# A change to a kernel

A Trainium2 kernel in Tile. Each change is traced through the code before it is run; then its result is given, and at the end why.

## The inputs

From the reference program:

~~~python
D_MODEL = 1024
BATCH = 1
SEQ = 512
DEPTH = 2
GRID_W = 64
CTX_LEN = 256
N_MOD = 9
FFN_HIDDEN = 2816
NORM_EPS = 1e-6
ROPE_THETA = 10000.0
Q_BLOCK = 128
DIFF_HEADS = 4
DIFF_HD = 64
MLA_HEADS = 4
MLA_Q_RANK = 256
MLA_KV_RANK = 128
MLA_NOPE = 128
MLA_ROPE = 64
MLA_V = 128
MLA_SCALE = (MLA_NOPE + MLA_ROPE) ** -0.5
SSD_HEADS = 16
SSD_HD = 64
SSD_INNER = SSD_HEADS * SSD_HD
SSD_GROUPS = 4
SSD_STATE = 128
SSD_CONV = 5
SSD_CHUNK = 128
NA_HEADS = 8
NA_HD = 64
NA_WIN_R = 8
NA_WIN_C = 16
DIFF_W = DIFF_HEADS * 2 * DIFF_HD
MLA_OUT = MLA_HEADS * MLA_V
AB_SIZES = (DIFF_W, DIFF_W, DIFF_W, MLA_Q_RANK, MLA_KV_RANK, MLA_ROPE)
IN_AB = DIFF_W * 3 + MLA_Q_RANK + MLA_KV_RANK + MLA_ROPE
MIX_AB = DIFF_W + MLA_OUT
SSD_CONV_CH = SSD_INNER + 2 * SSD_GROUPS * SSD_STATE
NA_W = NA_HEADS * NA_HD
CD_SIZES = (SSD_INNER, SSD_CONV_CH, 2 * SSD_HEADS, NA_W, NA_W, NA_W)
IN_CD = SSD_INNER + SSD_CONV_CH + 2 * SSD_HEADS + 3 * NA_W
MIX_CD = SSD_INNER + NA_W
~~~

The reference program's inputs, by name, type and shape:

~~~text
x: float32 [1, 512, 1024]
c: float32 [1, 1024]
ctx: float32 [1, 256, 1024]
c_ctx: float32 [1024]
w_mod: float32 [2, 1024, 9216]
b_mod: float32 [2, 9216]
g_ffn1: float32 [2, 1024]
w_ffn1_in: float32 [2, 1024, 5632]
w_ffn1_out: float32 [2, 2816, 1024]
g_mix: float32 [2, 1024]
g_ffn2: float32 [2, 1024]
w_ffn2_in: float32 [2, 1024, 5632]
w_ffn2_out: float32 [2, 2816, 1024]
ab_w_in: float32 [1, 1024, 1984]
ab_lam_q1: float32 [1, 64]
ab_lam_k1: float32 [1, 64]
ab_lam_q2: float32 [1, 64]
ab_lam_k2: float32 [1, 64]
ab_g_subln: float32 [1, 128]
ab_g_q: float32 [1, 256]
ab_w_uq: float32 [1, 256, 768]
ab_g_kv: float32 [1, 128]
ab_w_ukv: float32 [1, 128, 1024]
ab_w_out: float32 [1, 1024, 1024]
cd_w_in: float32 [1, 1024, 4640]
cd_conv_w: float32 [1, 5, 2048]
cd_conv_b: float32 [1, 2048]
cd_dt_bias: float32 [1, 2, 16]
cd_a_log: float32 [1, 2, 16]
cd_d_skip: float32 [1, 2, 16]
cd_g_norm: float32 [1, 1024]
cd_rpb: float32 [1, 8, 15, 31]
cd_w_out: float32 [1, 1536, 1024]
g_final: float32 [1024]
~~~

## The kernel

This version passes the check below. Parts that the changes do not touch are left out, as marked.

~~~python
import math
from contextlib import ExitStack
import numpy as np
import concourse.bass as bass
import concourse.tile as tile
from concourse import mybir
F32 = mybir.dt.float32
F32R = mybir.dt.float32r
BF16 = mybir.dt.bfloat16
AF = mybir.ActivationFunctionType
ALU = mybir.AluOpType
AX = mybir.AxisListType
P = 128
D = 1024
KD = D // P
NX = 512
NC = 256
T = NX + NC
FF = 2816
NFT = FF // P
EPS = 1e-6
GRID_W = 64
SLOT = 776
NU = 38
STREAMS = ((0, 0, NX), (1, NX, NC))
FINE = ((0, 0, 256), (0, 256, 256), (1, NX, NC))
def fine(streams):
    return FINE if len(streams) == 2 else FINE[:2]
class Acc:
    def __init__(self, parts):
        self.parts = parts
    def at(self, m, c0, n):
        for (p0, ap) in self.parts:
            if p0 <= c0 and c0 + n <= p0 + ap.shape[-1]:
                return ap[:m, c0 - p0:c0 - p0 + n]
        raise AssertionError
    def pieces(self, total):
        out = []
        for (p0, ap) in self.parts:
            n = min(ap.shape[-1], total - p0)
            if n > 0:
                out.append((p0, n, ap[:, :n]))
        return out
MLA_SCALE = 192.0 ** -0.5
LAMBDA_INIT = 0.8 - 0.6 * math.exp(0.0)
ROT = [(i + 16) % 32 for i in range(32)]
CONST_COLS = 128 + 256 + 2 + 128
class Hybrid:
    def __init__(self, es, tc, a):
        self.tc, self.nc, self.a = tc, tc.nc, a
        pool = lambda n, b, **k: es.enter_context(tc.tile_pool(name=n, bufs=b, **k))
        self.pc = pool("cst", 1)
        self.pwr = pool("wr", 4)
        self.pwh = pool("wh", 3)
        self.pe = pool("e", 2)
        self.pu = pool("u", NU)
        self.psm = pool("sm", 6)
        self.pps = pool("ps", 2, space=bass.MemoryType.PSUM)
        self.ppb = pool("pb", 4, space=bass.MemoryType.PSUM)
        self.pd = pool("dr", 1, space=bass.MemoryType.DRAM)
        self.bg = []
    def u(self, n=T, dt=F32, name="u"):
        t = self.pu.tile([P, SLOT], dt, tag="u", name=name)
        return t[:, :n]
    def sm(self, n, name, bufs=None, dt=F32):
        k = {} if bufs is None else {"bufs": bufs}
        return self.psm.tile([P, n], dt, tag=f"sm_{name}", name=name, **k)
    def ps(self, name="ps"):
        return self.pps.tile([P, 1024], F32, tag="ps", name=name)
    def pb(self, name="pb"):
        return self.ppb.tile([P, 512], F32, tag="pb", name=name)
    def wraw(self, src):
        n = src.shape[-1]
        r = self.pwr.tile([P, 1024], F32, tag="wr", name="wraw")[:, :n]
        self.nc.sync.dma_start(r, src)
        return r
    def wload(self, src, pool=False):
        nc = self.nc
        n = src.shape[-1]
        r = self.wraw(src)
        H = self.pwh.tile([P, 1024], F32R, tag="wH", name="wH")[:, :n]
        L = self.pwh.tile([P, 1024], F32R, tag="wL", name="wL")[:, :n]
        nc.scalar.copy(H, r)
        (nc.gpsimd if pool else nc.vector).tensor_tensor(L, r, H.bitcast(F32), ALU.subtract)
        return H, L
    def mm3(self, out, l, r, start, stop):
        mm = self.nc.tensor.matmul
        mm(out, l[0], r[0], start=start, stop=False)
        mm(out, l[0], r[1], start=False, stop=False)
        mm(out, l[1], r[0], start=False, stop=stop)
    def acc2(self, name):
        return Acc([(0, self.ps(name))])
    def acc2b(self, name):
        return Acc([(0, self.pb(name)), (NX, self.pb(name))])
    def accs(self, n, name):
        return [self.acc2(name) if i < 2 else self.acc2b(name) for i in range(n)]
    def proj(self, blocks, streams, rhs, nk):
        for (s, c0, n) in streams:
            for k in range(nk):
                for acc, (WH, WL), w0, wk, m in blocks:
                    lo = w0 + wk * k
                    self.mm3(acc.at(m, c0, n), (WH[:, lo:lo + m], WL[:, lo:lo + m]),
                             (rhs[0][k][:, c0:c0 + n], rhs[1][k][:, c0:c0 + n]), k == 0, k == nk - 1)
    def split(self, src, H, L, pool=False):
        nc = self.nc
        nc.scalar.copy(H, src)
        (nc.gpsimd if pool else nc.vector).tensor_tensor(L, src, H.bitcast(F32), ALU.subtract)
    def evac_split(self, src, H, L, scale=None):
        nc = self.nc
        if scale is None:
            nc.scalar.copy(H, src)
            nc.vector.tensor_tensor(L, src, H.bitcast(F32), ALU.subtract)
        else:
            nc.scalar.activation(H, src, AF.Identity, scale=scale)
            nc.vector.scalar_tensor_tensor(L, src, scale, H.bitcast(F32), ALU.mult, ALU.subtract)
    def tick(self, n):
        for _ in range(n):
            if self.bg:
                self.bg.pop(0)()
    def pipeline(self, items):
        active = []
        def step():
            for g in list(reversed(active)):
                try:
                    next(g)
                except StopIteration:
                    active.remove(g)
        for it in items:
            if callable(it):
                it()
            else:
                active.append(it)
                step()
        while active:
            step()
    def load(self):
        nc, a = self.nc, self.a
        c = self.pc
        self.cst = c.tile([P, CONST_COLS], F32, name="cst")
        nc.scalar.dma_start(self.cst, a["consts"])
        self.ident = self.cst[:, 0:128]
        self.tri2 = self.cst[:, 128:384]
        self.sel = self.cst[:, 384:386]
        self.ones = self.cst[:, 386:514]
        self.x = c.tile([P, KD, T], F32, name="x")
        self.bmod = c.tile([P, 2, 9, KD], F32, name="bmod")
        nc.scalar.dma_start(self.bmod, a["bmod"])
        self.gcol = c.tile([P, 7, KD], F32, name="gcol")
        nc.scalar.dma_start(self.gcol, a["gcol"])
        self.neghalf = c.tile([P, 8], F32, name="neghalf")
        nc.gpsimd.memset(self.neghalf, -0.5)
        self.mod = [c.tile([P, 9, KD, 2], F32, name=f"mod{l}") for l in range(2)]
        self.gsc = c.tile([P, 6, KD, 2], F32, name="gsc")
        self.half = c.tile([P, 4, KD, 2], F32, name="half")
    def load_x(self):
        for k in range(KD):
            self.nc.sync.dma_start(self.x[:, k], self.a["xT"][:, k])
    def silu_c(self):
        nc, a = self.nc, self.a
        cc = self.sm(KD * 2, "ccol", 1)
        nc.scalar.dma_start(cc, a["ccol"])
        self.sc = self.pc.tile([P, KD, 32], F32, name="sc")
        nc.gpsimd.memset(self.sc, 0.0)
        nc.scalar.activation(self.sc[:, :, 0:2], cc.rearrange("p (k s) -> p k s", s=2), AF.Silu)
    def silu_rows(self):
        nc, a = self.nc, self.a
        self.cb = []
        for s in range(2):
            row = []
            for h in range(2):
                t = self.u(512, name="cb")
                nc.scalar.dma_start(t, a["crow"][s:s + 1, h * 512:(h + 1) * 512].to_broadcast((P, 512)))
                nc.scalar.activation(t, t, AF.Silu)
                row.append(t)
            self.cb.append(row)
    def mod_first(self, dt):
        nc = self.nc
        acc = self.pb("modacc")
        for hf in range(2):
            r = self.wraw(self.a["wmodA"][dt][:, hf * 1024:(hf + 1) * 1024])
            for i in range(4):
                nc.tensor.matmul(acc[32 * i:32 * i + 32, 0:256], self.sc[:, hf * 4 + i, :], r[:, i * 256:(i + 1) * 256],
                                 start=hf == 0, stop=hf == 1, tile_position=(0, 32 * i))
        s = self.u(256, name="modrow")
        nc.vector.tensor_copy(s, acc[:, 0:256])
        cp = self.pb("modcol")
        for j in range(2):
            nc.tensor.matmul(cp[:, 2 * j:2 * j + 2], s[:, j * 128:(j + 1) * 128], self.sel, start=True, stop=True)
        for j in range(2):
            nc.vector.tensor_scalar(self.mod[0][:, j, dt], cp[:, 2 * j:2 * j + 2], self.bmod[:, 0, j, dt:dt + 1], None, ALU.add)
        self.gscale(0, 0, dt)
    def gscale(self, l, which, dt=None):
        sl = slice(0, KD) if dt is None else slice(dt, dt + 1)
        n = sl.stop - sl.start
        gi = which * 2 + l
        ns = 1 if l == 1 and which == 2 else 2
        self.nc.vector.scalar_tensor_tensor(
            self.gsc[:, gi, sl, :ns], self.mod[l][:, 3 * which + 1, sl, :ns], 1.0,
            self.gcol[:, gi, sl].unsqueeze(2).to_broadcast([P, n, ns]), ALU.add, ALU.mult)
    def half_scale(self, l, which):
        i = l * 2 + which
        ns = 1 if l == 1 and which == 1 else 2
        self.nc.vector.tensor_scalar(self.half[:, i, :, :ns], self.mod[l][:, 2 + 6 * which, :, :ns], 0.5, None, ALU.mult)
    def mod_block(self, l, j, dt, streams):
        nc = self.nc
        src = self.a["wmodT0"][j - 2, dt] if l == 0 else self.a["wmodT1"][j, dt]
        r = self.wraw(src)
        acc = self.sm(4, "modp", 4)
        for s in streams:
            for h in range(2):
                junk = self.u(512, name="junk")
                nc.vector.scalar_tensor_tensor(junk, r[:, h * 512:(h + 1) * 512], 1.0, self.cb[s][h],
                                               ALU.mult, ALU.mult, accum_out=acc[:, 2 * s + h:2 * s + h + 1])
        for s in streams:
            nc.vector.scalar_tensor_tensor(self.mod[l][:, j, dt, s:s + 1], acc[:, 2 * s:2 * s + 1],
                                           self.bmod[:, l, j, dt:dt + 1], acc[:, 2 * s + 1:2 * s + 2], ALU.add, ALU.add)
    def queue_mods(self, l, js):
        self.silu_rows()
        both = lambda j: l == 0 or j < 5
        for j in js:
            for dt in range(KD):
                self.bg.append(lambda l=l, j=j, dt=dt: self.mod_block(l, j, dt, (0, 1) if both(j) else (0,)))
            if j % 3 == 1:
                self.bg.append(lambda l=l, j=j: self.gscale(l, j // 3))
            elif j in (2, 8):
                self.bg.append(lambda l=l, j=j: self.half_scale(l, j // 6))
    def rstd(self, srcs, c0, n, count, eps):
        nc = self.nc
        nt = n // P
        ss = self.pb("ss")
        last = len(srcs) - 1
        for i, src in enumerate(srcs):
            for t in range(nt):
                nc.tensor.matmul(ss[:, 2 * t:2 * t + 2], src[:, c0 + t * P:c0 + (t + 1) * P], self.ones[:, 0:2],
                                 start=i == 0 and (t == 0 or last == 0), stop=i == last and (t == nt - 1 or last == 0))
        v = self.sm(8, "v")[:, :nt]
        nc.vector.tensor_scalar(v, ss[:, 0:2 * nt].rearrange("p (t two) -> p t two", two=2)[:, :, 0],
                                1.0 / count, eps, ALU.mult, ALU.add)
        r = self.sm(8, "r")[:, :nt]
        nc.gpsimd.tensor_tensor(r, v, self.neghalf[:, :nt], ALU.pow)
        return r
    def spread(self, r, n):
        bc = self.pb("bc") if n <= 512 else self.ps("bc")
        for t in range(n // P):
            self.nc.tensor.matmul(bc[:, t * P:(t + 1) * P], r[:, t:t + 1].to_broadcast([P, P]), self.ident, start=True, stop=True)
        return bc[:, :n]
    def norm_begin(self):
        self.acc = self.u(T, name="acc")
        self.sql = self.u(T, name="sql")
    def norm_add(self, k, c0, n):
        nc = self.nc
        x, sl = self.x[:, k, c0:c0 + n], slice(c0, c0 + n)
        if k == 0:
            nc.scalar.activation(self.acc[:, sl], x, AF.Square)
        elif k == KD - 1:
            nc.scalar.activation(self.sql[:, sl], x, AF.Square)
        else:
            sq = self.u(n, name="sq")
            nc.scalar.activation(sq, x, AF.Square)
            nc.vector.tensor_tensor(self.acc[:, sl], self.acc[:, sl], sq, ALU.add)
    def norm_finish(self, l, which, streams, pre=None):
        nc = self.nc
        self.hH = [self.u(T, F32R, "hH") for _ in range(KD)]
        self.hL = [self.u(T, F32R, "hL") for _ in range(KD)]
        gidx, shift_j = 2 * which + l, 3 * which
        for ci, (s, c0, n) in enumerate(fine(streams)):
            bc = self.spread(self.rstd((self.acc, self.sql), c0, n, D, EPS), n)
            late = []
            for k in range(KD):
                if pre is not None and ci == 0:
                    pre(k)
                t = self.u(n, name="nt")
                nc.vector.tensor_tensor(t, self.x[:, k, c0:c0 + n], bc, ALU.mult)
                nc.vector.tensor_scalar(t, t, self.gsc[:, gidx, k, s:s + 1], self.mod[l][:, shift_j, k, s:s + 1], ALU.mult, ALU.add)
                H, L = self.hH[k][:, c0:c0 + n], self.hL[k][:, c0:c0 + n]
                nc.scalar.copy(H, t)
                late.append((L, t, H))
                if k:
                    self.low(*late.pop(0))
            self.low(*late.pop(0))
    def low(self, L, t, H):
        self.nc.vector.tensor_tensor(L, t, H.bitcast(F32), ALU.subtract)
    def resid(self, acc, d, ch, scal, norm):
        s, c0, n = ch
        xs = self.x[:, d, c0:c0 + n]
        self.nc.vector.scalar_tensor_tensor(xs, acc.at(P, c0, n), scal[:, d, s:s + 1], xs, ALU.mult, ALU.add)
        if norm and n == 256 and d >= KD - 3:
            self.norm_add(d, c0, n)
    def out_proj(self, nk, wsrc, rhs, streams, scal, norm):
        if norm:
            self.norm_begin()
        ntail = 3 if norm else 0
        tot = sum(st[2] for st in streams)
        for d in range(KD - ntail):
            w = self.wload(wsrc(d))
            acc = self.acc2("po")
            for st in streams:
                self.proj([(acc, w, 0, P, P)], [st], rhs, nk)
                self.resid(acc, d, st, scal, False)
            if norm:
                self.norm_add(d, 0, tot)
        if norm:
            tail = range(KD - ntail, KD)
            w = [self.wload(wsrc(d)) for d in tail]
            accs = self.accs(ntail, "po")
            for ch in fine(streams):
                for i, d in enumerate(tail):
                    self.proj([(accs[i], w[i], 0, P, P)], [ch], rhs, nk)
                    self.resid(accs[i], d, ch, scal, True)
    def ffn(self, l, which, streams, nticks, norm_after=True):
        nc, a = self.nc, self.a
        win, wout = a[f"win{l}{which}"], a[f"wout{l}{which}"]
        n = sum(s[2] for s in streams)
        f0 = 0
        for gi, nf in enumerate((8, 7, 7)):
            gH, gL = [], []
            pend = {}
            order = [(f0 + j, half) for j in range(nf) for half in range(2)]
            i = 0
            while i < len(order):
                head = gi == 0 and i == 0
                take = order[i:i + (3 if head else 1)]
                i += len(take)
                accs = self.accs(len(take), "pgu")
                blocks = [(acc, self.wload(win[2 * f + half]), 0, P, P) for acc, (f, half) in zip(accs, take)]
                self.proj(blocks, fine(streams) if head else streams, (self.hH, self.hL), KD)
                for acc, (f, half) in zip(accs, take):
                    if half == 0:
                        s = pend[f] = self.u(n, name="sg")
                        for (c0, w, ap) in acc.pieces(n):
                            nc.scalar.activation(s[:, c0:c0 + w], ap, AF.Silu)
                    else:
                        g = pend.pop(f)
                        for (c0, w, ap) in acc.pieces(n):
                            nc.vector.tensor_tensor(g[:, c0:c0 + w], g[:, c0:c0 + w], ap, ALU.mult)
                        H, L = self.u(n, F32R, "gH"), self.u(n, F32R, "gL")
                        self.split(g, H, L, pool=True)
                        gH.append(H)
                        gL.append(L)
                        self.tick(nticks)
            last = gi == 2
            src = lambda d: wout[d][:, f0 * P:(f0 + nf) * P]
            self.out_proj(nf, src, (gH, gL), streams, self.half[:, 2 * l + which], last and norm_after)
            f0 += nf
    def rope(self, acc, dst, scale):
        nc = self.nc
        for (c0, n, ap) in acc.pieces(T):
            nc.scalar.activation(dst[:, c0:c0 + n], ap, AF.Copy, scale=scale)
        rot = self.u(NX, name="rot")
        nc.vector.stream_shuffle(rot, dst[:, :NX], mask=ROT)
        nc.vector.tensor_tensor(rot, rot, self.rsin, ALU.mult)
        nc.vector.tensor_tensor(dst[:, :NX], dst[:, :NX], self.rcos, ALU.mult)
        nc.vector.tensor_tensor(dst[:, :NX], dst[:, :NX], rot, ALU.add)
    def rope_split(self, src, scale, name, put):
        f = self.u(T, name="ropef")
        self.rope(src, f, scale)
        yield
        H, L = self.u(T, F32R, name + "H"), self.u(T, F32R, name + "L")
        self.split(f, H, L)
        put((H, L))
    def softmax_parts(self, ps, cols):
        nc = self.nc
        nm = self.sm(1, "nm")
        nc.vector.tensor_reduce(nm, ps[:, :cols], op=ALU.max, axis=AX.X, negate=True)
        p = self.u(cols, name="p")
        s = self.sm(1, "psum")
        nc.scalar.activation(p, ps[:, :cols], AF.Exp, bias=nm, scale=1.0, accum_out=s)
        r = self.sm(1, "rsum")
        nc.vector.reciprocal(r, s)
        return p, r, s
    def transposes(self, src, n, out):
        for t in range(n):
            self.nc.tensor.transpose(out[:, t * P:(t + 1) * P], src[:, t * P:(t + 1) * P], self.ident)
    def head_values(self, vp, t, out):
        nc = self.nc
        for hd in range(4):
            src = vp[:, hd * P:(hd + 1) * P]
            if (hd + t) % 2:
                nc.vector.tensor_copy(out[hd][:, t], src)
            else:
                nc.scalar.copy(out[hd][:, t], src)
    def key_chunks(self, qt):
        return ((0, NX), (NX, NC)) if qt < 4 else ((NX, NC),)
    def mixer_ab(self):
        nc, a = self.nc, self.a
        h = (self.hH, self.hL)
        rt = self.u(NX, name="rcos")
        nc.sync.dma_start(rt, a["rope"][:, 0])
# ... lines 389 to 392 left out
        small = self.pc.tile([P, 8], F32, name="absmall")
# ... lines 394 to 403 left out
        nlam = self.pc.tile([P, 1], F32, name="nlam")
        nc.vector.scalar_tensor_tensor(nlam, le[:, 1:2], LAMBDA_INIT, le[:, 0:1], ALU.subtract, ALU.subtract)
        def block(i):
            w = self.wload(a["wabqk"][i])
            p = self.acc2("pq")
            self.proj([(p, w, 0, P, P)], STREAMS, h, KD)
            return p
        qk = {}
        def head_block(hd, which, acc=None):
            put = lambda v: qk.__setitem__((hd, which), v)
            acc = block(2 * hd + which) if acc is None else acc
            yield from self.rope_split(acc, 1.0 if which else 0.125, "qk"[which], put)
        cat = [None] * 8
        nc.vector.tensor_scalar(small[:, 4:5], small[:, 0:1], 1.0 - LAMBDA_INIT, None, ALU.mult)
        def to_cat(o, gcol, idx):
            pt = self.ps("pt")
            self.transposes(o, 6, pt)
            H, L = self.u(T, F32R, "catH"), self.u(T, F32R, "catL")
            self.evac_split(pt[:, :T], H, L, gcol)
            cat[idx] = (H, L)
        def turned(p, n):
            at = self.u(n * P, name="at")
            for t0 in range(0, n, 4):
                m = min(4, n - t0)
                pt = self.pb("pt")
                self.transposes(p[:, t0 * P:], m, pt)
                nc.scalar.copy(at[:, t0 * P:(t0 + m) * P], pt[:, :m * P])
            return at
        def pv(at, kts, v, hd):
            po = self.pb("po")
            for i, kt in enumerate(kts):
                nc.tensor.matmul(po[:, :P], at[:, i * P:(i + 1) * P], v[hd][:, kt],
                                 start=i == 0, stop=i == len(kts) - 1)
            return po[:, :P]
        ods, sss = {}, {}
        def diff(hd, qt):
# ... lines 440 to 449 left out
            for c in range(2):
                sc = self.ps("sc")
                rows = slice(64 * c, 64 * c + 64)
                for (c0, w) in self.key_chunks(qt):
                    self.mm3(sc[:, c0 - off:c0 - off + w], (q[0][rows, qs], q[1][rows, qs]),
                             (k[0][rows, c0:c0 + w], k[1][rows, c0:c0 + w]), True, True)
                pr.append(self.softmax_parts(sc, n * P))
            (p0, r0, s0), (p1, r1, _) = pr
# ... lines 458 to 460 left out
            yield
            at = turned(p0, n)
            yield
            po = pv(at, kts, vd, hd)
            nc.vector.tensor_scalar(o[:, qs], po, r0, None, ALU.mult)
            sq = self.sm(P, "sqj", 2)
            nc.scalar.activation(sq, o[:, qs], AF.Square, accum_out=ss[:, qt:qt + 1])
            if qt == 5:
                yield
                v = self.sm(8, "v")[:, :6]
                nc.vector.tensor_scalar(v, ss[:, :6], 1.0 / P, EPS, ALU.mult, ALU.add)
                r = self.sm(8, "r")[:, :6]
                nc.gpsimd.tensor_tensor(r, v, self.neghalf[:, :6], ALU.pow)
# ... lines 474 to 478 left out
        def mla(hd, qt):
# ... lines 480 to 489 left out
            for (c0, w) in self.key_chunks(qt):
                out = sc[:, c0 - off:c0 - off + w]
                self.mm3(out, (qn[0][:, qs], qn[1][:, qs]), (kn[0][:, c0:c0 + w], kn[1][:, c0:c0 + w]), True, False)
                self.mm3(out, (qr[0][rows, qs], qr[1][rows, qs]), (kr[0][rows, c0:c0 + w], kr[1][rows, c0:c0 + w]), False, True)
            p, r, _ = self.softmax_parts(sc, n * P)
            yield
            at = turned(p, n)
            yield
            po = pv(at, kts, lat["v"], hd)
            nc.vector.tensor_scalar(o[:, qs], po, r, None, ALU.mult)
            if qt == 5:
# ... lines 501 to 505 left out
        accs = self.accs(3, "pq")
        self.proj([(acc, self.wload(a["wabqk"][i]), 0, P, P) for i, acc in enumerate(accs)], FINE, h, KD)
        items = [head_block(i // 2, i % 2, acc) for i, acc in enumerate(accs)] + [head_block(1, 1)]
        vd = [self.u(T, name="vh").rearrange("p (t e) -> p t e", e=P) for _ in range(4)]
        def values():
            vp = [self.ps("vp") for _ in range(2)]
            vb = [vp[0][:, 0:512], vp[0][:, 512:1024], vp[1][:, 0:512], vp[1][:, 512:1024], self.pb("vp"), self.pb("vp")]
            for kp in range(4):
                w = self.wload(a["wabv"][kp])
                for kk in range(2):
                    k = 2 * kp + kk
                    for t in range(6):
                        self.mm3(vb[t],
                                 (h[0][k][:, t * P:(t + 1) * P], h[1][k][:, t * P:(t + 1) * P]),
                                 (w[0][:, kk * 512:(kk + 1) * 512], w[1][:, kk * 512:(kk + 1) * 512]),
# ... lines 521 to 527 left out
        spots = [(2, 0), (2, 1), (2, 2), (2, 3), (2, 4), (2, 5), (3, 0), (3, 1), (3, 2), (3, 3), (3, 4)]
        for sp, c in zip(spots, lat_calls, strict=True):
            extra[sp] = c
        for hd in range(4):
# ... lines 532 to 538 left out
        self.pipeline(items)
        self.out_proj(4, half_w(0), half_rhs(0), STREAMS, self.mod[0][:, 5], False)
        self.out_proj(4, half_w(1), half_rhs(1), STREAMS, self.mod[0][:, 5], True)
    def latent(self, block, small, lat):
        nc, a = self.nc, self.a
        raw = []
        def project(i):
            p = block(8 + i)
            if i == 3:
                yield from self.rope_split(p, 1.0, "kr", lambda v: lat.__setitem__("kr", v))
            else:
                f = self.u(T, name="lat")
                nc.scalar.copy(f, p.at(P, 0, T))
                raw.append(f)
        def normed(fs, count, gs, key):
# ... lines 554 to 559 left out
            yield
            r = self.rstd((acc,), 0, T, count, EPS)
            yield
            yield
            bc = self.spread(r, T)
            for f, g in zip(fs, gs):
                nc.vector.scalar_tensor_tensor(f, f, g, bc, ALU.mult, ALU.mult)
            yield
            lat[key] = ([], [])
            for f, g in zip(fs, gs):
                H, L = self.u(T, F32R, "latH"), self.u(T, F32R, "latL")
# ... lines 571 to 573 left out
        def queries(b):
            if b % 3 == 0:
                lat["wq"] = self.wload(a["wuq"][b // 3])
            p = self.acc2("puq")
            self.proj([(p, lat["wq"], (b % 3) * 256, P, P)], STREAMS, lat["cq"], 2)
            if b < 4:
                H, L = self.u(T, F32R, "qnH"), self.u(T, F32R, "qnL")
                self.evac_split(p.at(P, 0, T), H, L, MLA_SCALE)
                lat.setdefault("qn", []).append((H, L))
                yield
            else:
                yield from self.rope_split(p, MLA_SCALE, "qr", lambda v: lat.setdefault("qr", []).append(v))
        def keys(hd):
            if hd == 0:
                lat["w"] = self.wload(a["wukv"])
                lat["kn"] = []
            p = self.acc2("pkn")
            self.proj([(p, lat["w"], hd * P, P, P)], STREAMS, lat["ckv"], 1)
            H, L = self.u(T, F32R, "knH"), self.u(T, F32R, "knL")
            self.evac_split(p.at(P, 0, T), H, L)
            lat["kn"].append((H, L))
            yield
        def values(j):
            ckv, w = lat["ckv"], lat["w"]
            if j == 0:
                lat["v"] = [self.u(T, name="vh").rearrange("p (t e) -> p t e", e=P) for _ in range(4)]
            for t in range(2 * j, 2 * j + 2):
                vp = self.pb("pvm")
                ts = slice(t * P, (t + 1) * P)
                self.mm3(vp, (ckv[0][0][:, ts], ckv[1][0][:, ts]), (w[0][:, 512:1024], w[1][:, 512:1024]), True, True)
                self.head_values(vp, t, lat["v"])
            yield
# ... lines 606 to 611 left out
    def mixer_cd(self):
        nc, a = self.nc, self.a
        h = (self.hH, self.hL)
        convw = self.pc.tile([P, 16, 6], F32, name="convw")
        nc.scalar.dma_start(convw, a["convw"])
        nc.vector.tensor_scalar(convw, convw, 0.5, None, ALU.mult)
        rows = self.pc.tile([P, 3, 32], F32, name="rows")
        nc.scalar.dma_start(rows, a["cdrows"].unsqueeze(0).to_broadcast((P, 3, 32)))
        dsum = self.pc.tile([P, 16], F32, name="dsum")
        nc.vector.tensor_tensor(dsum, rows[:, 2, 0:16], rows[:, 2, 16:32], ALU.add)
        yspill = self.pd.tile([KD, P, NX], F32, name="yspill")
        vspill = self.pd.tile([T, 512], F32, name="vspill")
        csd = self.pd.tile([4, 2, 16, P], F32, name="csd")
# ... lines 625 to 641 left out
        def tcol(t):
            return t * P if t < 4 else 514 + (t - 4) * P
        def tok_transposes(y, name):
            o = self.u(T, name=name)
            for t0, n in ((0, 4), (4, 2)):
                pt = self.pb("ptt")
                for t in range(n):
                    nc.tensor.transpose(pt[:, t * P:(t + 1) * P], y[:, tcol(t0 + t):tcol(t0 + t) + P], self.ident)
                nc.scalar.copy(o[:, t0 * P:(t0 + n) * P], pt[:, :n * P])
            return o
        grp = [{"x": [None, None]} for _ in range(4)]
        def xbc_done(g, kind, p):
            y = conv(p, {"b": 8 + g, "x0": 2 * g, "x1": 2 * g + 1, "c": 12 + g}[kind], NX if kind == "c" else T, kind)
            if kind == "c":
                grp[g]["cT"] = y
                return
            yield
            yield
            o = tok_transposes(y, "tok")
            if kind == "b":
                grp[g]["bT"], grp[g]["b"] = y, o
            else:
                grp[g]["x"][int(kind[1])] = o
        def xbc(g, kind):
            bi = {"b": 8 + g, "x0": 2 * g, "x1": 2 * g + 1, "c": 12 + g}[kind]
            w = self.wload(a["wxbc"][bi])
            p = self.acc2("pxbc")
            self.proj([(p, w, 0, P, P)], STREAMS[:1] if kind == "c" else STREAMS, h, KD)
            yield from xbc_done(g, kind, p)
        def xbc_first(kinds):
            accs = self.accs(3, "pxbc")
            blocks = [(acc, self.wload(a["wxbc"][{"b": 8, "x0": 0, "x1": 1}[kind]]), 0, P, P) for acc, kind in zip(accs, kinds)]
            self.proj(blocks, FINE, h, KD)
            return [xbc_done(0, kind, acc) for kind, acc in zip(kinds, accs)]
# ... lines 676 to 695 left out
        tt = self.pc.tile([P, 192], F32, name="dtv")
        dtt = self.pc.tile([P, 192], F32, name="dtt")
        cs = self.pc.tile([P, 2, 6, 16], F32, name="cs")
        ecs = self.pc.tile([P, 2, 6, 16], F32, name="ecs")
        etot = self.pc.tile([P, 2, 6, 16], F32, name="etot")
        wst = self.pc.tile([P, 2, 6, 16], F32, name="wst")
        ldt = self.pc.tile([P, 192], F32, name="ldt")
# ... lines 703 to 769 left out
        def states(g):
# ... lines 771 to 783 left out
            for i in range(5):
                for dr in range(2):
                    t = seqs[dr][i]
                    pst = self.pb("pst")
                    for b in range(2):
                        nc.tensor.matmul(pst[:, b * P:(b + 1) * P], grp[g]["b"][:, t * P:(t + 1) * P], xws[dr][b][:, t * P:(t + 1) * P],
                                         start=True, stop=True)
                    if i == 0:
                        S = self.u(256, name="S")
                        nc.scalar.copy(S, pst[:, :256])
                    else:
                        S = xcols[4 * dr + ((i - 1) if dr == 0 else (4 - i))]
# ... lines 796 to 801 left out
        def chunk(g, t):
# ... lines 803 to 809 left out
            E = self.pe.tile([P, 1024], F32, tag="E", name="E")
# ... lines 811 to 816 left out
            pg = self.pb("pg")
            nc.tensor.matmul(pg[:, :P], bT[:, ts], cT[:, ts], start=True, stop=True)
            gm3 = self.u(256, name="gm").rearrange("p (d l) -> p d l", d=2)
            nc.vector.tensor_tensor(gm3, pg[:, :P].unsqueeze(1).to_broadcast([P, 2, P]),
                                    self.tri2.rearrange("p (d l) -> p d l", d=2), ALU.mult)
            yield
            for dr in range(2):
                for hh in range(4):
                    e_, hd = E4[:, dr, hh], 4 * g + hh
                    nc.scalar.activation(e_, e_, AF.Relu, scale=-1.0, bias=cs[:, dr, t, hd:hd + 1])
                    nc.scalar.activation(e_, e_, AF.Exp, scale=-1.0, bias=ldd[:, dr, t, hd:hd + 1])
            nc.vector.tensor_tensor(E4, E4, gm3.unsqueeze(2).to_broadcast([P, 2, 4, P]), ALU.mult)
            nc.vector.tensor_tensor(E4[:, 0], E4[:, 0], E4[:, 1], ALU.add)
            yield
            po, py = self.pb("po"), self.pb("py")
            for dr in range(2):
                nc.tensor.matmul(po[:, dr * 256:(dr + 1) * 256], cT[:, ts], xcols[4 * dr + t], start=True, stop=True)
            for hh in range(4):
                nc.tensor.matmul(py[:, hh * 64:(hh + 1) * 64], E4[:, 0, hh], xx[hh // 2][:, t, hh % 2],
                                 start=True, stop=True)
            nc.vector.tensor_tensor(yd[:, :512].rearrange("p (d h q) -> p d h q", d=2, h=4),
                                    po.rearrange("p (d h q) -> p d h q", d=2, h=4),
# ... lines 839 to 848 left out
            v = self.sm(8, "v")[:, :4]
            nc.vector.tensor_scalar(v, ss, 1.0 / 1024, EPS, ALU.mult, ALU.add)
            r = self.sm(8, "r")[:, :4]
            nc.gpsimd.tensor_tensor(r, v, self.neghalf[:, :4], ALU.pow)
# ... lines 853 to 857 left out
            for b in range(2):
# ... lines 859 to 862 left out
                o = self.u(512, name="yT")
                nc.scalar.copy(o, pt)
                nc.sync.dma_start(yspill[2 * g + b], o)
        vgrid = vspill[0:NX].rearrange("(r c w) d -> c r w d", r=8, w=8)
        nqk, nsp, vpc, orow, oT = {}, {}, {}, {}, [None] * 4
        def na_v(half):
            px = self.ps("pvx")
            pc = self.pb("pvc")
            for hf in range(2):
                w = self.wload(a["wnv"][half, hf])
                for kk in range(4):
                    k = hf * 4 + kk
                    for t in range(6):
                        out = px[:, t * 256:(t + 1) * 256] if t < 4 else pc[:, (t - 4) * 256:(t - 3) * 256]
                        self.mm3(out, (h[0][k][:, t * P:(t + 1) * P], h[1][k][:, t * P:(t + 1) * P]),
                                 (w[0][:, kk * 256:(kk + 1) * 256], w[1][:, kk * 256:(kk + 1) * 256]),
                                 k == 0 and t % 2 == 0, k == KD - 1 and t % 2 == 1)
            for j in range(3):
                v = self.u(512, name="vn")
                if j % 2:
                    nc.vector.tensor_copy(v, px[:, 512:1024])
                else:
                    nc.scalar.copy(v, pc if j else px[:, 0:512])
                dst = vspill[j * 256:(j + 1) * 256, half * 256:(half + 1) * 256].rearrange("(t p) d -> p t d", p=P)
                nc.sync.dma_start(dst, v.rearrange("p (t d) -> p t d", t=2))
            yield
        def na_load(half):
            cols = slice(half * 256, (half + 1) * 256)
            for grp3 in ((0, 2, 1), (3, 5, 4), (6, 8, 9)):
                v = self.u(T, name="vt")
                for i, cb in enumerate(grp3):
                    dst = v[:, i * 256:(i + 1) * 256]
                    if cb < 7:
# ... lines 896 to 901 left out
        def na_proj(i):
            n = T if i % 2 else NX
            w = self.wload(a["wnqk"][i])
            acc = self.acc2("pn")
            self.proj([(acc, w, 0, P, P)], STREAMS if n > NX else STREAMS[:1], h, KD)
            p = acc.parts[0][1]
            f = self.u(n, name="nf")
            nc.scalar.activation(f[:, 0:NX].rearrange("p (c r w) -> p c r w", c=8, w=8),
                                 p[:, 0:NX].rearrange("p (r c w) -> p c r w", r=8, w=8), AF.Copy, scale=1.0 if i % 2 else 0.125)
            if n > NX:
                nc.scalar.copy(f[:, NX:T], p[:, NX:T])
            nqk[i] = f
            yield
        def na_split(i):
            f = nqk.pop(i)
            n = T if i % 2 else NX
            H, L = self.u(n, F32R, "nH"), self.u(n, F32R, "nL")
            self.split(f, H, L)
            nsp[i] = (H, L)
            if i % 2:
                hp = i // 2
                nsp[("b", hp)] = [self.u(T, name="rpb") for _ in range(2)]
                for e_ in range(2):
                    nc.sync.dma_start(nsp[("b", hp)][e_], a["rpb"][2 * hp + e_])
            yield
# ... lines 927 to 929 left out
        def na_unit(hp, gq):
            q, k, bias = nsp[2 * hp], nsp[2 * hp + 1], nsp[("b", hp)]
            sc = self.ps("nsc")
            sc2 = sc.rearrange("p (e k) -> p e k", e=2)
            qs = slice(gq * P, (gq + 1) * P)
            for e_ in range(2):
                rows_ = slice(64 * e_, 64 * e_ + 64)
                l = (q[0][rows_, qs], q[1][rows_, qs])
                ks = slice(kstart[gq], kstart[gq] + 256)
                self.mm3(sc2[:, e_, 0:256], l, (k[0][rows_, ks], k[1][rows_, ks]), True, True)
                self.mm3(sc2[:, e_, 256:512], l, (k[0][rows_, NX:T], k[1][rows_, NX:T]), True, True)
                nc.vector.tensor_tensor(sc2[:, e_, 0:256], sc2[:, e_, 0:256], bias[e_][:, pat[gq] * 256:pat[gq] * 256 + 256], ALU.add)
            nm = self.sm(2, "nnm", 4)
            nc.vector.tensor_reduce(nm, sc2, op=ALU.max, axis=AX.X, negate=True)
            s = self.sm(2, "nsum", 4)
            ps = []
            for e_ in range(2):
                p = self.u(512, name="np")
                nc.scalar.activation(p, sc2[:, e_], AF.Exp, bias=nm[:, e_:e_ + 1], scale=1.0, accum_out=s[:, e_:e_ + 1])
                ps.append(p)
            r = self.sm(2, "nrs", 4)
# ... lines 951 to 953 left out
            for e_ in range(2):
                pt = self.pb("npt")
                self.transposes(ps[e_], 4, pt)
                at = self.u(512, name="nat")
                if e_:
                    nc.vector.tensor_copy(at, pt)
                else:
                    nc.scalar.copy(at, pt)
                ats.append(at)
            yield
            if gq == 0:
# ... lines 965 to 979 left out
            H, L = self.u(NX, F32R, "oH"), self.u(NX, F32R, "oL")
            pp = pto.rearrange("p (c r w) -> p r c w", r=8, w=8)
            nat = lambda ap: ap.rearrange("p (r c w) -> p r c w", r=8, w=8)
            nc.scalar.copy(nat(H), pp)
            nc.vector.tensor_tensor(nat(L), pp, nat(H).bitcast(F32), ALU.subtract)
            oT[hp] = (H, L)
# ... lines 986 to 1000 left out
        for hp in range(4):
            for gq in range(4):
                items.append(na_unit(hp, gq))
                if hp < 3 and gq in (1, 2):
                    items.append(na_split(2 * hp + 1 + gq))
        self.pipeline(items)
        ysT = []
        for b in range(KD):
            f = self.u(NX, name="yld")
            nc.sync.dma_start(f, yspill[b])
            H, L = self.u(NX, F32R, "yH"), self.u(NX, F32R, "yL")
            self.split(f, H, L)
            ysT.append((H, L))
        hl = lambda v: ([c[0] for c in v], [c[1] for c in v])
        self.out_proj(8, lambda d: a["wcdo1"][d], hl(ysT), STREAMS[:1], self.mod[1][:, 5], False)
        self.out_proj(4, lambda d: a["wcdo2"][d], hl(oT), STREAMS[:1], self.mod[1][:, 5], True)
    def final(self, out):
        nc = self.nc
        for (s, c0, n) in FINE[:2]:
            bc = self.spread(self.rstd((self.acc, self.sql), c0, n, D, EPS), n)
            for k in range(KD):
                o = self.u(n, name="fin")
                nc.vector.scalar_tensor_tensor(o, self.x[:, k, c0:c0 + n], self.gcol[:, 6, k:k + 1], bc, ALU.mult, ALU.mult)
                nc.sync.dma_start(out[:, k, c0:c0 + n], o)
    def run(self, out):
        self.load()
        self.silu_c()
        self.load_x()
        self.norm_begin()
        for k in range(KD):
            self.norm_add(k, 0, T)
        self.norm_finish(0, 0, STREAMS, pre=self.mod_first)
        self.queue_mods(0, range(2, 9))
        self.ffn(0, 0, STREAMS, 3)
        self.tick(1000)
        self.norm_finish(0, 1, STREAMS)
        self.mixer_ab()
        self.norm_finish(0, 2, STREAMS)
        self.queue_mods(1, range(0, 5))
        self.ffn(0, 1, STREAMS, 2)
        self.tick(1000)
        self.norm_finish(1, 0, STREAMS)
        self.queue_mods(1, range(5, 9))
        self.ffn(1, 0, STREAMS, 2)
        self.tick(1000)
        self.norm_finish(1, 1, STREAMS)
        self.mixer_cd()
        self.norm_finish(1, 2, STREAMS[:1])
        self.ffn(1, 1, STREAMS[:1], 0)
        self.final(out)
def _consts():
    c = np.zeros((P, CONST_COLS), np.float32)
    c[:, 0:128] = np.eye(P)
    i = np.arange(P)
    c[:, 128:256] = i[:, None] <= i[None, :]
    c[:, 256:384] = i[:, None] >= i[None, :]
    for g in range(4):
        for s in range(2):
            c[32 * g + s, 384 + s] = 1.0
    c[:, 386:514] = 1.0
    return c
def _rope():
    t = np.arange(NX)
    row = (t // GRID_W).astype(np.float32)
    col = (t % GRID_W).astype(np.float32)
    nf = 16
    freqs = (np.float32(10000.0) ** (-np.arange(nf, dtype=np.float32) / np.float32(nf))).astype(np.float32)
    ar, ac = row[:, None] * freqs, col[:, None] * freqs
    ang = np.concatenate([ar, ar, ac, ac], axis=-1).astype(np.float32)
    cos, sin = np.cos(ang), np.sin(ang)
    sign = np.where((np.arange(64) % 32) < 16, -1.0, 1.0).astype(np.float32)
    tab = np.stack([cos.T, (sin * sign).T], axis=1)
    return np.ascontiguousarray(np.concatenate([tab, tab], axis=0).astype(np.float32))
def _rpb_index():
# ... lines 1075 to 1081 left out
    for g, b0 in ((0, 0), (1, 1), (3, 4)):
        qcol = (16 * g + ql)[:, None]
        kcol = (8 * b0 + kb * 8 + kc8)[None]
        lo = np.clip(qcol - 8, 0, GRID_W - 16)
        ok = (kcol >= lo) & (kcol < lo + 16)
        ins.append(ok)
        dcs.append(np.where(ok, kcol - qcol + 15, 31))
    dc = np.stack(dcs, 1)
    return np.broadcast_to(dr[:, None], dc.shape), dc
def _layout(i):
# ... lines 1092 to 1108 left out
    for l in range(2):
        for which, nm in enumerate(("ffn1", "ffn2")):
            wi, wo = i[f"w_{nm}_in"][l], i[f"w_{nm}_out"][l]
            o[f"win{l}{which}"] = f(wi.reshape(KD, P, 2, NFT, P).transpose(3, 2, 1, 0, 4).reshape(2 * NFT, P, D))
            o[f"wout{l}{which}"] = f(wo.reshape(NFT, P, KD, P).transpose(2, 1, 0, 3).reshape(KD, P, FF))
    colblk = lambda w: f(w.reshape(KD, P, -1, P).transpose(2, 1, 0, 3).reshape(-1, P, D))
    pairblk = lambda w: f(w.reshape(4, 2, P, 512).transpose(0, 2, 1, 3).reshape(4, P, D))
# ... lines 1116 to 1147 left out
def hybrid_kernel(tc, args, out):
    with ExitStack() as es:
        Hybrid(es, tc, args).run(out)
def kernel(**inputs):
# ... lines 1152 to 1156 left out
    for name, v in arrays.items():
        feed[f"in_{name}"] = v
        args[name] = nc.dram_tensor(f"in_{name}", v.shape, mybir.dt.from_np(v.dtype), kind="ExternalInput").ap()
    out = nc.dram_tensor("out_y", (P, KD, NX), F32, kind="ExternalOutput").ap()
# ... lines 1161 to 1166 left out
~~~

## The check

Each version is built for the chip and then run in the instruction-level simulator with its race detector on. The run must end, and the outputs must be finite and agree with the reference within bounds. A version can fail by a data race, a semaphore race, a deadlock, NaN or inf, wrong values, a read of memory that it has not written, or a refusal by the build. The simulator fills memory that was never written with NaN and refuses most reads of bytes that still belong to an earlier tile. Tile gives a tile its slot at its first write; tiles of one tag take their slots in the order in which the code first writes them, while other ready work may be reordered; a deadlock over slots is found when the kernel is built.

## Change 1, to the kernel above

~~~diff
--- before.py
+++ after.py
@@ -58,7 +58,7 @@
         self.pps = pool("ps", 2, space=bass.MemoryType.PSUM)
         self.ppb = pool("pb", 4, space=bass.MemoryType.PSUM)
         self.pd = pool("dr", 1, space=bass.MemoryType.DRAM)
-        self.bg = []
+        self.bg, self.due, self.rate = [], 0.0, 0.0
     def u(self, n=T, dt=F32, name="u"):
         t = self.pu.tile([P, SLOT], dt, tag="u", name=name)
         return t[:, :n]
@@ -94,6 +94,13 @@
         return Acc([(0, self.pb(name)), (NX, self.pb(name))])
     def accs(self, n, name):
         return [self.acc2(name) if i < 2 else self.acc2b(name) for i in range(n)]
+    def proj_k(self, blocks, streams, rhs, nk):
+        for k in range(nk):
+            for acc, (WH, WL), w0, wk, m in blocks:
+                lo = w0 + wk * k
+                for (s, c0, n) in streams:
+                    self.mm3(acc.at(m, c0, n), (WH[:, lo:lo + m], WL[:, lo:lo + m]),
+                             (rhs[0][k][:, c0:c0 + n], rhs[1][k][:, c0:c0 + n]), k == 0, k == nk - 1)
     def proj(self, blocks, streams, rhs, nk):
         for (s, c0, n) in streams:
             for k in range(nk):
@@ -114,9 +121,11 @@
             nc.scalar.activation(H, src, AF.Identity, scale=scale)
             nc.vector.scalar_tensor_tensor(L, src, scale, H.bitcast(F32), ALU.mult, ALU.subtract)
     def tick(self, n):
-        for _ in range(n):
-            if self.bg:
-                self.bg.pop(0)()
+        self.due += n
+        while self.due >= 1 and self.bg:
+            self.due -= 1
+            self.bg.pop(0)()
+        self.due = min(self.due, 1.0)
     def pipeline(self, items):
         active = []
         def step():
@@ -258,17 +267,15 @@
             sq = self.u(n, name="sq")
             nc.scalar.activation(sq, x, AF.Square)
             nc.vector.tensor_tensor(self.acc[:, sl], self.acc[:, sl], sq, ALU.add)
-    def norm_finish(self, l, which, streams, pre=None):
+    def norm_finish(self, l, which, streams):
         nc = self.nc
         self.hH = [self.u(T, F32R, "hH") for _ in range(KD)]
         self.hL = [self.u(T, F32R, "hL") for _ in range(KD)]
         gidx, shift_j = 2 * which + l, 3 * which
-        for ci, (s, c0, n) in enumerate(fine(streams)):
+        for (s, c0, n) in fine(streams):
             bc = self.spread(self.rstd((self.acc, self.sql), c0, n, D, EPS), n)
             late = []
             for k in range(KD):
-                if pre is not None and ci == 0:
-                    pre(k)
                 t = self.u(n, name="nt")
                 nc.vector.tensor_tensor(t, self.x[:, k, c0:c0 + n], bc, ALU.mult)
                 nc.vector.tensor_scalar(t, t, self.gsc[:, gidx, k, s:s + 1], self.mod[l][:, shift_j, k, s:s + 1], ALU.mult, ALU.add)
@@ -278,6 +285,20 @@
                 if k:
                     self.low(*late.pop(0))
             self.low(*late.pop(0))
+    def norm_first(self):
+        nc = self.nc
+        self.hH = [self.u(T, F32R, "hH") for _ in range(KD)]
+        self.hL = [self.u(T, F32R, "hL") for _ in range(KD)]
+        bc = self.spread(self.rstd((self.acc, self.sql), 0, T, D, EPS), T)
+        for k in range(KD):
+            self.mod_first(k)
+            t, f = self.u(T, name="nt"), self.u(T, name="nt")
+            nc.vector.tensor_tensor(t, self.x[:, k], bc, ALU.mult)
+            for (s, c0, n) in STREAMS:
+                nc.scalar.activation(f[:, c0:c0 + n], t[:, c0:c0 + n], AF.Identity,
+                                     bias=self.mod[0][:, 0, k, s:s + 1], scale=self.gsc[:, 0, k, s:s + 1])
+            nc.scalar.copy(self.hH[k], f)
+            self.low(self.hL[k], f, self.hH[k])
     def low(self, L, t, H):
         self.nc.vector.tensor_tensor(L, t, H.bitcast(F32), ALU.subtract)
     def resid(self, acc, d, ch, scal, norm):
@@ -297,6 +318,7 @@
             for st in streams:
                 self.proj([(acc, w, 0, P, P)], [st], rhs, nk)
                 self.resid(acc, d, st, scal, False)
+            self.tick(self.rate)
             if norm:
                 self.norm_add(d, 0, tot)
         if norm:
@@ -307,9 +329,10 @@
                 for i, d in enumerate(tail):
                     self.proj([(accs[i], w[i], 0, P, P)], [ch], rhs, nk)
                     self.resid(accs[i], d, ch, scal, True)
-    def ffn(self, l, which, streams, nticks, norm_after=True):
+    def ffn(self, l, which, streams, rate, norm_after=True):
         nc, a = self.nc, self.a
         win, wout = a[f"win{l}{which}"], a[f"wout{l}{which}"]
+        self.rate = rate
         n = sum(s[2] for s in streams)
         f0 = 0
         for gi, nf in enumerate((8, 7, 7)):
@@ -323,7 +346,10 @@
                 i += len(take)
                 accs = self.accs(len(take), "pgu")
                 blocks = [(acc, self.wload(win[2 * f + half]), 0, P, P) for acc, (f, half) in zip(accs, take)]
-                self.proj(blocks, fine(streams) if head else streams, (self.hH, self.hL), KD)
+                if head and l + which == 0:
+                    self.proj_k(blocks, streams, (self.hH, self.hL), KD)
+                else:
+                    self.proj(blocks, fine(streams) if head else streams, (self.hH, self.hL), KD)
                 for acc, (f, half) in zip(accs, take):
                     if half == 0:
                         s = pend[f] = self.u(n, name="sg")
@@ -337,7 +363,7 @@
                         self.split(g, H, L, pool=True)
                         gH.append(H)
                         gL.append(L)
-                        self.tick(nticks)
+                    self.tick(self.rate)
             last = gi == 2
             src = lambda d: wout[d][:, f0 * P:(f0 + nf) * P]
             self.out_proj(nf, src, (gH, gL), streams, self.half[:, 2 * l + which], last and norm_after)
@@ -1029,19 +1055,19 @@
         self.norm_begin()
         for k in range(KD):
             self.norm_add(k, 0, T)
-        self.norm_finish(0, 0, STREAMS, pre=self.mod_first)
+        self.norm_first()
         self.queue_mods(0, range(2, 9))
-        self.ffn(0, 0, STREAMS, 3)
+        self.ffn(0, 0, STREAMS, 1.0)
         self.tick(1000)
         self.norm_finish(0, 1, STREAMS)
         self.mixer_ab()
         self.norm_finish(0, 2, STREAMS)
         self.queue_mods(1, range(0, 5))
-        self.ffn(0, 1, STREAMS, 2)
+        self.ffn(0, 1, STREAMS, 0.7)
         self.tick(1000)
         self.norm_finish(1, 0, STREAMS)
         self.queue_mods(1, range(5, 9))
-        self.ffn(1, 0, STREAMS, 2)
+        self.ffn(1, 0, STREAMS, 0.6)
         self.tick(1000)
         self.norm_finish(1, 1, STREAMS)
         self.mixer_cd()
~~~

### Trace

1. Hunks in order.
   - `__init__` adds `self.due`, `self.rate`: Python state only.
   - New `proj_k`: loops k, block, stream; writes the PSUM accumulators of tags "ps" and "pb".
   - `tick` becomes fractional: it decides when `mod_block`, `gscale` and `half_scale` are issued.
   - `norm_finish` loses `pre`.
   - New `norm_first`: one "ps" tile for `bc`, two "u" tiles per k, ACT Identity with pointer bias and scale, writes `hH`, `hL`.
   - `out_proj` gains `self.tick(self.rate)` per d outside the tail.
   - `ffn` takes `rate`; its head of `ffn(0,0)` uses `proj_k`; the tick moves out of the `else`, to both halves.
   - `run` has the new call and rates 1.0, 0.7, 0.6, 0.

2. `norm_first`, statistics. `rstd((acc, sql), 0, T, ...)` gives nt = 6. The writes are `ss[:, 0:2]` to `ss[:, 10:12]` in one bank. With two sources, last = 1, so `start` is true only at i=0, t=0, and `stop` only at i=1, t=5. The first matmul clears the bank's bits; t=1..5 at i=0 overwrite and set them; i=1 adds. The Trainium skill's PSUM page gives exactly this idiom: start only on the first matmul in the bank, with disjoint columns. The sources are written over 0..767: `norm_add(k, 0, T)` writes `acc` at k=0 and adds for k=1..6, and `sql` is written at k=7. `v`, `r` and `neghalf` have 8 columns, and 6 are used.

3. `spread(r, 768)` takes `self.ps("bc")`, because n > 512. Six 128-column matmuls fill columns 0..767, four in bank 0 and two in bank 1, each closed by start and stop. A later start clears bits but no data, and nothing accumulates afterwards. DVE then reads `bc` over 768 columns with `self.x[:, k]` as the other input: one PSUM input only, and the printed latent code makes the same kind of read.

4. The affine. `mod_first(k)` is issued before the readers. It writes `self.mod[0][:, 0, k]` and `[:, 1, k]` for both streams, then `gscale(0, 0, k)` writes `self.gsc[:, 0, k, :2]`. The ACT lines read bias `mod[0][:, 0, k, s:s+1]` and scale `gsc[:, 0, k, s:s+1]`, both F32 [P,1], for s=0 over 0..511 and s=1 over 512..767. Is the index right? `gidx = 2*which + l` = 0 and `shift_j` = 0, so it equals the removed path. ACTIVATE computes func(scale*in+bias), and pointer operands are allowed for both. `f` is fully written before `nc.scalar.copy(self.hH[k], f)`; `low` subtracts H from f. At k=0, 3 and 7 only k changes. The values agree up to rounding.

5. Slots of "u" in `norm_first`. `hH` and `hL` get slots only when written. At k=7 there are at most 16 of them plus modrow, t and f; `acc` and `sql` were last read in `rstd`. That is far below 38.

6. `proj_k` in PSUM. `STREAMS` is (0,512) and (512,256). For a "ps" accumulator [P,1024] these are its first and second bank; for `acc2b` they are two separate "pb" tiles. At k=0 each bank gets one start; for k=1..7 start is false; the stop is at k=7. Could a second start erase an open group, as `FINE` would with (0,256) and (256,256) open together in one bank? The call passes `streams`, not `fine(streams)`, so each bank holds one group. m=128 covers all four quadrants. Weight columns are `lo = 128*k`, up to 1024: in range.

7. "ps" and "pb" around the head. `bc` holds one "ps" slot until the DVE multiply of k=7; acc0 may take the other, and acc1 needs the one `bc` leaves. Does that close a cycle? `bc`'s last reader comes earlier in the code and depends on nothing in the head. PE work of `mod_first(7)` precedes it, and its weight DMAs precede the head's in tag "wr". `acc2b` takes two "pb" slots after all modacc and modcol tiles, whose readers are also earlier. Every slot waits on older code, so the cost is a stall. The head keeps three wH and wL pairs live, and those tags have three slots.

8. `tick` by hand. First call: due = 0+1.0, one item popped, due 0. With 0.7 after a drain, due starts at 1.0: 1.7, pop, 0.7; then 1.4, pop, 0.4; then 1.1, pop, 0.1; then 0.8, no pop. `tick(1000)` pops at most about 1000, and the longest queue is 60, so it empties; due is clamped to 1.0.

9. Are modulations written before use? In `ffn(0,0)` the queue starts with eight blocks of j=2 and then `half_scale(0,0)`, the ninth item. Group 0 calls tick 16 times (8 f, two halves) before its `out_proj` reads `self.half[:, 0]`. The ninth call writes it, so no NaN is read. The whole queue is 56+2+2 = 60. Ticks are 16+8, 14+8, 14+5 = 65, and `tick(1000)` follows before `norm_finish(0,1)`. `half[:,1]` comes from j=8, drained there. `ffn(0,1)` queues 40+3 = 43 items, drained before `norm_finish(1,0)` reads `gsc` index 1; `half[:,2]` from j=2 is among them. `ffn(1,0)` queues 32+2 = 34, drained before `norm_finish(1,1)`; `mod[1][:,5]` for stream 0, `gscale(1,2)` and `half[:,3]` are there. `ffn(1,1)` has rate 0 and an empty queue.

10. Slot peak with ticks at both halves. In group 0 the live set is 16 (`hH`, `hL`) + 4 (`cb`) = 20. At f=7, half 0: 14 g tiles + sg = 35, one junk makes 36. At half 1: sg, H, L make 37 during the split; sg then dies, leaving 36, and one junk makes 37. Each junk has no later reader, so the four follow one another. In the new `out_proj` tick: 16+4+16 = 36, plus junk 37. Is 38 exceeded anywhere? Group 2's last `out_proj` holds 14 g, `cb` 4 if not drained, `acc`, `sql`, `sq`, junk = 22, with `hH` and `hL` already past their last read. Group 1 holds 34 plus sg and junk. Group 1's first tiles may wait for group 0's g tiles, but those waits point to matmuls earlier in the code.

11. Other tags in added ticks. `mod_block` takes a "wr" slot, read only by its own DVE lines, and "modp" has 4 slots. In `out_proj` the tick comes after both streams' `resid`, so no open accumulator depends on it. In `mixer_ab` and `mixer_cd`, `out_proj` also ticks with a leftover rate, but `bg` is empty: nothing is issued. `norm_finish` has no remaining caller with `pre`.

12. Weighing. The riskiest new access is `self.half[:, 0]` in the first `out_proj`, closed by 16 ticks against a ninth item; next is the `proj_k` start per bank, closed by `STREAMS` splitting at 512. In `ffn` the "u" peak stays at 37 of 38 in code order. A small doubt remains over slot scheduling around `bc` and the head. The forecast is a pass.

Verdict before the run: it passes the check (chance of passing: 88 in 100).

### Result

The version passed the check.

## Why change 1 passed

A near version read memory that it had not written, or went out of bounds:

~~~text
RuntimeError: Attempt to read data for sbuf tensor half_93 (id: 14) accessed memory that's uninitialized
~~~

From that version to this one:

~~~diff
--- before.py
+++ after.py
@@ -59,5 +59,5 @@
         self.ppb = pool("pb", 4, space=bass.MemoryType.PSUM)
         self.pd = pool("dr", 1, space=bass.MemoryType.DRAM)
-        self.bg = []
+        self.bg, self.due, self.rate = [], 0.0, 0.0
     def u(self, n=T, dt=F32, name="u"):
         t = self.pu.tile([P, SLOT], dt, tag="u", name=name)
@@ -122,7 +122,9 @@
             nc.vector.scalar_tensor_tensor(L, src, scale, H.bitcast(F32), ALU.mult, ALU.subtract)
     def tick(self, n):
-        for _ in range(n):
-            if self.bg:
-                self.bg.pop(0)()
+        self.due += n
+        while self.due >= 1 and self.bg:
+            self.due -= 1
+            self.bg.pop(0)()
+        self.due = min(self.due, 1.0)
     def pipeline(self, items):
         active = []
@@ -317,4 +319,5 @@
                 self.proj([(acc, w, 0, P, P)], [st], rhs, nk)
                 self.resid(acc, d, st, scal, False)
+            self.tick(self.rate)
             if norm:
                 self.norm_add(d, 0, tot)
@@ -327,7 +330,8 @@
                     self.proj([(accs[i], w[i], 0, P, P)], [ch], rhs, nk)
                     self.resid(accs[i], d, ch, scal, True)
-    def ffn(self, l, which, streams, nticks, norm_after=True):
+    def ffn(self, l, which, streams, rate, norm_after=True):
         nc, a = self.nc, self.a
         win, wout = a[f"win{l}{which}"], a[f"wout{l}{which}"]
+        self.rate = rate
         n = sum(s[2] for s in streams)
         f0 = 0
@@ -360,5 +364,5 @@
                         gH.append(H)
                         gL.append(L)
-                        self.tick(nticks)
+                    self.tick(self.rate)
             last = gi == 2
             src = lambda d: wout[d][:, f0 * P:(f0 + nf) * P]
@@ -1054,5 +1058,5 @@
         self.norm_first()
         self.queue_mods(0, range(2, 9))
-        self.ffn(0, 0, STREAMS, 1)
+        self.ffn(0, 0, STREAMS, 1.0)
         self.tick(1000)
         self.norm_finish(0, 1, STREAMS)
@@ -1060,9 +1064,9 @@
         self.norm_finish(0, 2, STREAMS)
         self.queue_mods(1, range(0, 5))
-        self.ffn(0, 1, STREAMS, 2)
+        self.ffn(0, 1, STREAMS, 0.7)
         self.tick(1000)
         self.norm_finish(1, 0, STREAMS)
         self.queue_mods(1, range(5, 9))
-        self.ffn(1, 0, STREAMS, 2)
+        self.ffn(1, 0, STREAMS, 0.6)
         self.tick(1000)
         self.norm_finish(1, 1, STREAMS)
~~~

The weak place is `self.half[:, 0]`, which `resid` in the first `out_proj` of `ffn(0, 0, ...)` reads as `scal[:, d, s:s + 1]`. Only `half_scale(0, 0)` writes it. `queue_mods(0, range(2, 9))` puts that call ninth, after the eight `mod_block` calls of j=2, and a queued call becomes an instruction only when `tick` pops it.

In the near version `self.tick(nticks)` with `nticks` 1 stood inside the `else`, so it ran once per `f`: eight pops in group 0, one short of the ninth. The first `resid` therefore read `half` before any writer had been issued. The message names `half_93` as uninitialized, which fits.

In this version `self.tick(self.rate)` stands after the `if/else` and runs for both halves: 16 pops at rate 1.0, the ninth of them `half_scale(0, 0)`. The added tick in `out_proj` cannot be what saves the read, because it follows the d=0 `resid`. The kernel before the change popped 3 × 8 = 24 items there.

The later `half` indices are written before their readers, at the latest by `self.tick(1000)`. The deciding rule is from the code: Python call order decides whether the write precedes the read. Tile orders the accesses that are issued; it does not create the missing write.

The trace in hindsight. The forecast was right. Step 9 decided it: it counted `half_scale(0, 0)` as the ninth item against 16 calls in group 0, and the near version's eight calls and its message confirm that this count is the one that matters. Recounted: 56+2+2 = 60 queued items against 24+22+19 = 65 ticks, then 43 and 34 items; the "u" count of 20+14+3 = 37 of 38; the 0.7 sequence of step 8. The pass settles step 12's doubt over slots around `bc` and the head, as far as the build and the simulator go; a chip was not run. No deciding step rested on left-out lines.

To carry over. When a change alters how often queued background work is popped, count the pops made before the first reader of each value that the queue writes, and compare them with that writer's position in the queue.
